# A change to a kernel

A Trainium2 kernel in raw Bass. Each change is traced through the code before it is run; then its result is given, and at the end why.

## The inputs

From the reference program:

~~~python
D_MODEL = 1024
BATCH = 1
SEQ = 512
DEPTH = 2
A_HEADS = 4
A_DK = 128
A_DV = 128
A_KD = A_HEADS * A_DK
A_WIDTH = A_HEADS * A_DV
A_CHUNK = 64
B_Q_HEADS = 8
B_KV_HEADS = 2
B_HEAD_DIM = 64
B_WIDTH = B_Q_HEADS * B_HEAD_DIM
B_KV_WIDTH = B_KV_HEADS * B_HEAD_DIM
WINDOW = 128
ROPE_DIM = B_HEAD_DIM // 4
ROPE_THETA = 500000.0
AB_IN_WIDTH = 2 * A_KD + 2 * A_WIDTH + B_WIDTH + 2 * B_KV_WIDTH
AB_OUT_WIDTH = A_WIDTH + B_WIDTH
POOL_WINDOWS = (2, 4, 8, 16)
POOL_GROUPS = 4
POOL_GROUP = D_MODEL // POOL_GROUPS
D_FF = 2816
CONV_WIDTH = 3
N_EVEN = (DEPTH + 1) // 2
N_ODD = DEPTH // 2
ALPHA = (2.0 * DEPTH) ** 0.25
BETA = (8.0 * DEPTH) ** -0.25
LN_EPS = 1e-5
RMS_EPS = 1e-6
F32 = jnp.float32
CTX_LEN = 256
GRID_W = 64
N_EVEN_2 = (DEPTH + 1) // 2
N_ODD_2 = DEPTH // 2
N_MOD = 6
EPS = 1e-6
MIX_WIDTH = D_MODEL
FOURIER_WIDTH = MIX_WIDTH // 2
FOURIER_GROUPS = 4
FOURIER_GROUP_DIM = FOURIER_WIDTH // FOURIER_GROUPS
GLA_HEADS = 4
GLA_DV = GLA_VAL_WIDTH // GLA_HEADS
def setup_inputs(seed=0):
    out = dict(first_inputs(seed))
    for name, value in second_inputs(seed + 1).items():
        if name != "x":
            out[name + "_2"] = value
    return out
def setup_inputs(seed=0):
    import zlib
    import numpy as np
    out = dict(_drawn_inputs(seed))
    spreads = {}
    factors = {'hgrn_norm_g': 8.0,
     'attn_sinks': 8.0,
     'pool_scale': 8.0,
     'ffn_conv_b': 8.0,
     'g_norm_mix_2': 3.739,
     'g_norm_ffn_2': 3.175,
     'g_norm_final_2': 2.723,
     'g_gla_out_2': 7.183,
     'g_q_2': 8.0,
     'g_k_2': 8.0,
     'b_ffn_conv_2': 3.739}
    for name, (base, spread) in spreads.items():
        noise = np.random.default_rng([zlib.crc32(name.encode()), seed]).standard_normal(out[name].shape)
        drawn = base * np.exp(spread * noise) if base else spread * noise
        out[name] = __import__('jax').numpy.asarray(drawn.astype(out[name].dtype))
    for name, factor in factors.items():
        out[name] = (out[name] * factor).astype(out[name].dtype)
    return out
~~~

## The kernel

This version passes the check below. Parts that the changes do not touch are left out, as marked.

~~~python
from contextlib import ExitStack, contextmanager
import numpy as np
import concourse.bass as bass
from concourse import mybir
F32 = mybir.dt.float32
F32R = mybir.dt.float32r
I32 = mybir.dt.int32
U8 = mybir.dt.uint8
ALU = mybir.AluOpType
ACT = mybir.ActivationFunctionType
AX = mybir.AxisListType
P = 128
D = 1024
KD = D // P
CTX, LAT = 256, 512
TALL = CTX + LAT
CHUNK = 128
LEVELS = 7
F_FF = 2816
# ... lines 20 to 25 stand in the diff
NEG = -1.0e30
TWO_PI = 2.0 * np.pi
LATS = slice(CTX, TALL)
HEAD_ORDER = [0, 2, 4, 6, 1, 3, 5, 7]
class Ticket:
    def __init__(self, counter, value, loop):
        self.counter, self.value, self.loop = counter, value, loop
class Counter:
    def __init__(self, name, sem):
        self.name, self.sem, self.value = name, sem, 0
class Loop:
    def __init__(self, index, count, strides):
        self.index, self.count, self.strides, self.closed = index, count, strides, False
class Program:
    def __init__(self, nc, ctx):
# ... lines 41 to 47 stand in the diff
        for t in tickets:
            if t is None:
                continue
            value = t.value
            if t.loop is not None and t.loop.closed:
                value += (t.loop.count - 1) * t.loop.strides.get(t.counter.name, 0)
            inside = t.loop is not None and not t.loop.closed
            key = (engine, t.counter.name, inside)
            if self.waited.get(key, -1) >= value:
                continue
            self.waited[key] = value
            if inside:
                value = self.engines[engine].snap(value + t.loop.index * t.loop.strides.get(t.counter.name, 0))
            due.append((t.counter.sem, value))
        for sem, value in due:
            self.engines[engine].wait_ge(sem, value)
    def previous(self, t):
        return Ticket(t.counter, t.value - t.loop.strides[t.counter.name], t.loop)
    def done(self, name, instruction, step=1):
        c = self.counters[name]
        instruction.then_inc(c.sem, step)
        c.value += step
        return Ticket(c, c.value, self.loop)
    def at(self, name):
        return Ticket(self.counters[name], self.counters[name].value, self.loop)
    def pe(self, instruction):
        return self.done("pe", instruction)
    def act(self, instruction):
        return self.done("act", instruction)
    def dve(self, instruction):
        return self.done("dve", instruction)
# ... lines 79 to 81 left out
    def repeat(self, count, **strides):
        start = {k: c.value for k, c in self.counters.items()}
        self.waited = {}
        with self.nc.Fori(0, count) as i:
            loop = self.loop = Loop(i, count, strides)
            yield i
        made = {k: c.value - start[k] for k, c in self.counters.items() if c.value != start[k]}
        assert made == strides, f"a pass of this loop adds {made}"
        loop.closed, self.loop, self.waited = True, None, {}
        for k, n in strides.items():
            self.counters[k].value += (count - 1) * n
class Kernel:
    def __init__(self, nc, ctx, ins, out):
        self.nc, self.ins, self.out = nc, ins, out
        self.p = Program(nc, ctx)
        self.slot = 0
# ... lines 98 to 100 left out
        sb = lambda name, shape, dt=F32: ctx.enter_context(nc.sbuf_tensor(name, shape, dt))
        self.x = sb("x", [P, KD, TALL])
        self.h_hi = sb("h_hi", [P, KD, TALL], F32R)
        self.h_lo = sb("h_lo", [P, KD, TALL], F32R)
# ... lines 105 to 107 left out
        self.ones = sb("ones", [P, P])
        self.ident = sb("ident", [P, P])
        self.mods1 = sb("mods1", [P, 2, NMOD])
        self.mods2 = sb("mods2", [P, 2, NMOD, 2])
        self.small = sb("small", [P, SMALL_COLS])
# ... lines 113 to 118 stand in the diff
        self.x_tile, self.sq_free, self.tmp_free = [None] * KD, [None, None], [None, None]
    def col(self, name, i=0, n=1):
        at = SMALL[name][0] + i
        return self.small[:, at:at + n]
    def load(self, dst, src, *after):
        p = self.p
        p.wait("sp", *after)
        return p.done("load", self.nc.sync.dma_start(dst, src), 16)
# ... lines 127 to 131 left out
    table, at = {}, 0
# ... lines 133 to 136 left out
SMALL, SMALL_COLS = _small_table()
# ... lines 138 to 140 left out
class Stream:
    def __init__(self, k, name, first, count, kt, hi, lo, tokens, token_major=False):
# ... lines 143 to 152 stand in the diff
        tile = n if isinstance(n, int) else k.nc.sync.snap(n + self.first)
        p.wait("sp", k.free_w[s])
        cols = self.kt * P
        return p.done(f"w{s}", k.nc.sync.dma_start(k.w_raw[s][:, 0:cols], self.dram(tile)), 16)
    def split(self, s, loaded):
        k, p = self.k, self.k.p
        cols = self.kt * P
        raw, hi, lo = (t[s][:, 0:cols] for t in (k.w_raw, k.w_hi, k.w_lo))
        p.wait("act", loaded, k.free_hl[s])
        high = p.act(k.nc.scalar.activation(hi, raw, ACT.Copy))
        p.wait("dve", high)
        low = p.dve(k.nc.vector.tensor_tensor(lo, raw, hi.bitcast(F32), ALU.subtract))
        k.free_w[s] = low
        return low
    def product(self, s, low, ps):
# ... lines 168 to 171 left out
        if self.token_major:
            first = 0 if self.tokens == TALL else CTX
# ... lines 174 to 179 left out
                                                stop=c == self.kt - 1 and n == 2)
        else:
# ... lines 182 to 187 stand in the diff
        k.free_hl[s] = product
        return product
    def step(self, n, s, consume, has_next, has_fetch):
        k, p = self.k, self.k.p
        ps = k.ps[:, 2 * s:2 * s + 2, :]
        product = self.product(s, self.low[s], ps)
        if has_next:
            self.low[1 - s] = self.split(1 - s, self.loaded[1 - s])
        if has_fetch:
# ... lines 197 to 202 stand in the diff
        self.loaded, self.low = [None, None], [None, None]
        s = self.s0 = k.slot
        self.loaded[s] = self.fetch(0, s)
        self.loaded[1 - s] = self.fetch(1, 1 - s) if self.count > 1 else None
        self.low[s] = self.split(s, self.loaded[s])
        self.loaded[s] = self.fetch(2, s) if self.count > 2 else None
    def run(self, consume, **strides):
# ... lines 210 to 215 stand in the diff
            for n in ns:
                self.step(n, s0 if n % 2 == 0 else 1 - s0, consume, n + 1 < count, n + 3 < count)
        passes = (count - 2 - 3) // 2
        if passes < 2:
            tiles(range(count))
# ... lines 221 to 237 stand in the diff
        self.load(self.small[:, :], ins["small"])
        self.load(self.ident[:, :], ins["ident"])
# ... lines 240 to 293 stand in the diff
        if block == 0:
            return self.mods1[:, layer, at]
        return self.mods2[:, layer, at, seg]
    def split(self, f, t0, tn, value, made):
        p, nc = self.p, self.nc
        hi, lo = self.h_hi[:, f, t0:t0 + tn], self.h_lo[:, f, t0:t0 + tn]
        p.wait("act", made)
        high = p.act(nc.scalar.activation(hi, value, ACT.Copy))
        p.wait("dve", high)
        return p.dve(nc.vector.tensor_tensor(lo, value, hi.bitcast(F32), ALU.subtract))
    def residual(self, block, layer, m, tokens, gate=None):
        x_ready = self.x_done
        def consume(n, s, ps, product):
            p, nc = self.p, self.nc
            p.wait("dve", product, x_ready if isinstance(n, int) else None)
# ... lines 309 to 317 left out
    def column_sum(self, src, t0, tn, bank, square):
        p, nc = self.p, self.nc
        p.wait("pe", self.ones_set, self.bank_free)
# ... lines 321 to 346 left out
        t0, tn = CTX, LAT
        mean = self.mean[:, 0:tn]
        summed = self.column_sum(self.x, t0, tn, 6, False)
        p.wait("dve", summed)
        p.wait("act", summed)
        made = self.bank_free = p.dve(nc.vector.tensor_scalar(mean, self.ps[:, 6, 0:tn], 1.0 / D, None, ALU.mult))
# ... lines 353 to 356 left out
        summed = self.column_sum(self.x, t0, tn, 7, True)
# ... lines 358 to 366 left out
    def modulate1(self, layer, m, plain=None):
        p, nc = self.p, self.nc
        for f in range(KD):
            x = self.x[:, f, LATS]
            h = self.tmp[f % 2][:, 0:LAT] if plain is None else plain[:, f, :]
            p.wait("act", self.x_tile[f], self.mods_made, self.tmp_free[f % 2], self.sq_free[f % 2])
# ... lines 373 to 381 left out
    def rms_modulate(self, layer, m, gain, tokens):
        p, nc = self.p, self.nc
        for t0, tn, bank in segments(tokens):
            gains = self.gain[:, bank, :]
            p.wait("dve", self.mods_made, self.gain_read)
            gained = p.dve(nc.vector.tensor_tensor(gains, self.mods2[:, layer, (m + 1) * KD:(m + 2) * KD, bank],
                                                   self.col(gain, layer * KD, KD), ALU.mult))
            summed = self.column_sum(self.x, t0, tn, 6 + bank, True)
            rstd = self.reciprocal_root(t0, tn, 6 + bank, summed, D, EPS)
            for f in range(KD):
# ... lines 392 to 394 left out
                p.wait("act", gained, scaled)
                made = p.act(nc.scalar.activation(h, h, ACT.Identity, scale=self.gain[:, bank, f:f + 1],
# ... lines 397 to 417 stand in the diff
                    return self.small[:, at + j:at + j + 1] if isinstance(j, int) else self.small[:, bass.ds(j + at, 1)]
                def bias(j, part):
                    at = base_b + layer * parts * FT + part * FT + half * FG
                    return self.small[:, at + j:at + j + 1] if isinstance(j, int) else self.small[:, bass.ds(j + at, 1)]
                def convolve(j, part, ps, product, kept):
                    out = conv[part]
                    shifts = ((2, 0), (1, 1), (0, 2)) if block == 0 else ((1, 0), (0, 1), (-1, 2))
                    p.wait("act", product, kept)
                    for t0, tn, bank in segments(tokens):
                        centre = next(tap for d, tap in shifts if d == 0)
                        first = p.act(nc.scalar.activation(out[:, t0:t0 + tn], ps[:, bank, 0:tn], ACT.Identity,
# ... lines 429 to 440 left out
                tall = slice(t_first, TALL)
                def consume(n, s, ps, product):
# ... lines 443 to 446 left out
                    if is_u:
                        made = convolve(j, 0, ps, product, up.kept.get("silu"))
                        p.wait("act", made, up.kept.get("gated"))
# ... lines 450 to 456 stand in the diff
                        made = convolve(j, 1, ps, product, up.kept.get("gated"))
                        p.wait("dve", made, up.kept["silu"], up.kept.get("low"))
                        gated = p.dve(nc.vector.tensor_tensor(g[:, tall], act[:, tall], conv[1][:, tall], ALU.mult))
                        read = made
                    else:
                        p.wait("dve", product, up.kept["silu"], up.kept.get("low"))
                        read = gated = p.dve(nc.vector.tensor_tensor(g[:, tall], act[:, tall], ps[:, 1, 0:LAT], ALU.mult))
# ... lines 464 to 467 left out
                    low = up.kept["low"] = p.dve(nc.vector.tensor_tensor(lo, g[:, tall], hi.bitcast(F32), ALU.subtract))
                    self.g_done = low
                    return (read,)
# ... lines 471 to 478 stand in the diff
        orig = up.step
        def step(n, s, c, has_next, has_fetch):
# ... lines 481 to 483 left out
        up.step = step
        up.run(consume, act=conv + 2, dve=2 * conv + 2)
    def keep(self, dst, tokens, scale=1.0, func=ACT.Copy):
        t_first = TALL - tokens
        def consume(n, s, ps, product):
            p, nc = self.p, self.nc
            p.wait("act", product, self.z_free if isinstance(n, int) else None)
            for t0, tn, bank in segments(tokens):
                at = dst[:, n if isinstance(n, int) else bass.ds(n, 1), t0 - t_first:t0 - t_first + tn]
                if not isinstance(n, int):
                    at = at.rearrange("p o t -> p (o t)")
                self.z_done = p.act(nc.scalar.activation(at, ps[:, bank, 0:tn], func, scale=scale))
            return (self.z_done,)
        return consume
    def keep_token_major(self, dst, tokens, n0=0):
        tiles = tokens // P
        def consume(n, s, ps, product):
            p, nc = self.p, self.nc
            p.wait("act", product, self.z_free)
            for b in range((tiles + 3) // 4):
                m = min(4, tiles - 4 * b)
                self.z_done = p.act(nc.scalar.activation(
                    dst[:, 4 * b:4 * b + m, (n0 + n) * P:(n0 + n + 1) * P],
                    ps[:, b, 0:m * P].rearrange("p (t f) -> p t f", f=P), ACT.Copy))
            return (self.z_done,)
        return consume
    def straight(self, name, first, count, kt, hi, lo, tokens, consume, token_major=False, **strides):
        st = Stream(self, name, first, count, kt, hi, lo, tokens, token_major)
        st.start(self.h_done)
        st.run(consume, **strides)
# ... lines 514 to 516 left out
        read = ready
# ... lines 518 to 541 left out
    def load_masks(self, masks, name, att, after):
# ... lines 543 to 545 left out
        loaded = self.load(wide, self.ins[name], after)
        p.wait("pool", loaded)
# ... lines 548 to 553 left out
        last = None
# ... lines 555 to 568 left out
    def even_mixer1(self):
        p, nc, ins = self.p, self.nc, self.ins
        self.z_free = None
# ... lines 572 to 583 stand in the diff
            self.straight("out1", 0, KD, KD, self.h_hi, self.h_lo, LAT, self.residual(0, 0, 2, LAT), dve=2)
    def hgrn(self, ins, z, v, z_done):
        p, nc = self.p, self.nc
        H, NC = 4, LAT // CHUNK
        W = H * LAT
        with ExitStack() as ctx:
            sb = lambda name, shape, dt=F32: ctx.enter_context(nc.sbuf_tensor(name, shape, dt))
            flat = lambda a, i: a[:, i:i + H, :].rearrange("p h t -> p (h t)")
            q, f, gate = flat(z, 0), flat(z, 4), flat(z, 8)
            k = sb("hk", [P, W])
# ... lines 594 to 602 stand in the diff
            loaded, zeroed = self.load_masks(masks, "masks1", att, None)
            raw, e, prob, one_less = (lb[:, i * H:(i + 1) * H] for i in range(4))
            p.wait("dve", self.consts)
            made = p.dve(nc.vector.tensor_tensor(e, self.col("lb_raw", 0, H), self.col("lb_raw", 0, H), ALU.subtract))
            p.wait("act", made, z_done)
# ... lines 608 to 616 left out
            p.wait("dve", z_done)
# ... lines 618 to 704 left out
        summed = self.sq_free[n % 2] = p.pe(nc.tensor.matmul(self.ps[:, bank, 0:tn], self.ones[:, :], t, start=True, stop=True))
# ... lines 706 to 713 left out
    def transposes(self, dst, src, units, made):
        p, nc = self.p, self.nc
        for b0 in range(0, len(units), 8):
            pair = (b0 // 8) % 2
            group = units[b0:b0 + 8]
            p.wait("pe", made, self.att_free[pair])
            rows_n = group[0][0].stop - group[0][0].start
            for i, (rows, cols) in enumerate(group):
                last = nc.tensor.matmul(self.ps[:, 4 + 2 * pair + i // 4, (i % 4) * P:(i % 4) * P + rows_n], src[rows, cols],
                                        self.ident[rows, rows], is_transpose=True, start=True, stop=True)
            last = p.pe(last)
            p.wait("act", last)
            n = len(group)
            got = self.ps[:, 4 + 2 * pair:6 + 2 * pair, :].rearrange("p b (i t) -> p (b i) t", t=P)[:, 0:n, 0:rows_n]
            self.att_free[pair] = self.evicted = p.act(nc.scalar.activation(dst[:, b0:b0 + n, 0:rows_n], got, ACT.Copy))
        return last
    def window_attention(self, ins, z, zk, v, z_done):
        p, nc = self.p, self.nc
        NB, QT, NQ = LAT // P, 4, 8
        with ExitStack() as ctx:
# ... lines 734 to 738 left out
            kk = sb("kk1", [P, 2, LAT])
            mask = sb("wmask", [P, 2 * P])
# ... lines 741 to 747 stand in the diff
            p.wait("dve", loaded, self.h_done)
            made = p.dve(nc.vector.tensor_copy(ang[:, :], pos_i[:, :]))
# ... lines 750 to 769 left out
            for j in range(QT + 1):
                x = z[:, 12 + j, :] if j < QT else zk[:, 0, :]
                bank = 4 + j % 2
                p.wait("pe", loaded, z_done, rotated[j - 2] if j > 1 else self.h_done)
# ... lines 774 to 847 left out
    def pool_mixer(self, layer):
        p, nc, ins = self.p, self.nc, self.ins
        with ExitStack() as ctx:
# ... lines 851 to 856 left out
            gated = p.dve(nc.vector.tensor_tensor(gate[:, :], self.mods1[:, layer, 2 * KD:3 * KD], self.col("pool_scale", 0, KD), ALU.mult))
            p.wait("dve", self.h_done, loaded)
# ... lines 859 to 880 left out
    def even_mixer2(self):
        p, nc, ins = self.p, self.nc, self.ins
# ... lines 883 to 906 stand in the diff
        done = None
        for g in range(4):
            p.wait("pe", loaded, z_done, done, self.att_free[0], self.att_free[1])
            for t in range(TALL // P):
                last = nc.tensor.matmul(self.ps[:, 4 + t // 2, (t % 2) * 256:(t % 2) * 256 + 256],
# ... lines 912 to 918 stand in the diff
                nt = tn // P
                for part in range(2):
# ... lines 921 to 923 left out
                                                stop=part == 1 and t == nt - 1)
            got = p.pe(last)
# ... lines 926 to 932 stand in the diff
        p, nc, ins = self.p, self.nc, self.ins
        T, H, NC = TALL, 4, TALL // CHUNK
        W = 2 * T
        with ExitStack() as ctx:
            sb = lambda name, shape, dt=F32: ctx.enter_context(nc.sbuf_tensor(name, shape, dt))
            flat = lambda i, n: z[:, i:i + n, :].rearrange("p h t -> p (h t)")
# ... lines 939 to 941 left out
            att = sb("gatt", [P, H * NC, P])
# ... lines 943 to 953 stand in the diff
            made = p.dve(nc.vector.tensor_scalar(q, q, 0.125, None, ALU.mult))
            free = made
            sums = []
            for d in range(2):
                p.wait("pe", loaded, free, self.h_done)
# ... lines 959 to 1055 left out
            for h in range(H):
# ... lines 1057 to 1067 left out
                for t0, tn, bank in segments(T):
# ... lines 1069 to 1078 left out
                    p.wait("dve", silu)
# ... lines 1080 to 1083 left out
    def attention(self):
        p, nc, ins = self.p, self.nc, self.ins
        T, NH, NKV, NT = TALL, 8, 2, LAT // P
        NS = T // P
        with ExitStack() as ctx:
# ... lines 1089 to 1097 left out
            self.load(cos[:, :], ins["cos2"], self.h_done)
            self.load(sin[:, :], ins["sin2"])
# ... lines 1100 to 1107 stand in the diff
                x, gain = (k[:, j, :], self.col("gk")) if j < NKV else (q[:, j - NKV, :], self.col("gq"))
                parts = [(t0, tn) for t0, tn, _ in segments(T)] if j < NKV else [(0, LAT)]
                for t0, tn in parts:
# ... lines 1111 to 1116 left out
                    if tn == LAT:
                        p.wait("pe", normed, loaded, rs_free if j else None)
                        got = p.pe(nc.tensor.matmul(self.ps[:, 6, :], rot[:, :], xs, start=True, stop=True))
                        p.wait("dve", got, loaded, roped)
# ... lines 1121 to 1123 left out
                        ready = roped = p.dve(nc.vector.tensor_tensor(xs, xs, turned[:, :], ALU.add))
# ... lines 1125 to 1176 left out
    def final_norm(self):
        p, nc = self.p, self.nc
        summed = self.column_sum(self.x, CTX, LAT, 6, True)
        rstd = self.reciprocal_root(CTX, LAT, 6, summed, D, EPS)
        p.wait("dve", rstd)
        for f in range(KD):
            x = self.x[:, f, LATS]
            made = p.dve(nc.vector.scalar_tensor_tensor(x, x, self.col("gfin", f), self.rstd[:, LATS], ALU.mult, ALU.mult))
            p.wait("sp", made)
            stored = p.done("store", nc.sync.dma_start(self.out[:, f, :], x), 16)
        p.wait("sp", stored)
def build(nc, ins, out):
    with ExitStack() as ctx:
# ... lines 1190 to 1209 stand in the diff
        k.rms_modulate(0, 3, "gffn", TALL)
        k.ffn(1, 0, TALL)
# ... lines 1212 to 1253 left out
    r, col = np.meshgrid(np.arange(LAT // 64), np.arange(64), indexing="ij")
# ... lines 1255 to 1258 left out
    per = np.zeros(64, np.float32)
# ... lines 1260 to 1262 left out
def tiles(w, pad=None):
    rows, cols = w.shape
    return w.reshape(rows // P, P, cols // P, P).transpose(2, 1, 0, 3).reshape(cols // P, P, (rows // P) * P)
def columns(a):
    return np.moveaxis(a.reshape(*a.shape[:-1], a.shape[-1] // P, P), -1, 0).reshape(P, -1)
def layout(inputs):
# ... lines 1269 to 1274 left out
    parts = {
# ... lines 1276 to 1282 left out
        "cb2": columns(g["b_ffn_conv_2"]), "inv_freq": c["inv_freq"],
        "sinks": np.broadcast_to(g["attn_sinks"][:, HEAD_ORDER], (P, 8)),
# ... lines 1285 to 1292 stand in the diff
    a["pool"] = np.concatenate([tiles(g["pool_w"][0, i]) for i in range(4)])
    for name, up, down in (("0", g["ffn_w_up"], g["ffn_w_down"]), ("1", g["w_ffn_up_2"], g["w_ffn_down_2"])):
        for layer in range(2):
# ... lines 1296 to 1303 left out
    a["qkv"] = tiles(g["w_qkv_2"][0])
# ... lines 1305 to 1311 left out
    ins = {n: nc.dram_tensor(f"in_{n}", v.shape, mybir.dt.from_np(v.dtype), kind="ExternalInput").ap()
           for n, v in arrays.items()}
# ... lines 1314 to 1317 left out
~~~

## The check

Each version is built for the chip and then run in the instruction-level simulator with its race detector on. The run must end, and the outputs must be finite and agree with the reference within bounds. A version can fail by a data race, a semaphore race, a deadlock, NaN or inf, wrong values, a read of memory that it has not written, or a refusal by the build. The simulator fills memory that was never written with NaN and refuses most reads of bytes that still belong to an earlier tile.

## Change 1, to the kernel above

~~~diff
--- before.py
+++ after.py
@@ -20,6 +20,9 @@
 FT = F_FF // P
 FG = FT // 2
 NMOD = 6 * KD
+JW = 192
+JOBS = 6 * D // JW
+SEG_OF = {1: 0, 2: 1}
 BANK = 512
 ALPHA = 4.0 ** 0.25
 LN_EPS, RMS_EPS, EPS = 1e-5, 1e-6, 1e-6
@@ -41,7 +44,7 @@
         self.nc, self.loop, self.waited = nc, None, {}
         self.engines = {"pe": nc.tensor, "act": nc.scalar, "dve": nc.vector, "pool": nc.gpsimd, "sp": nc.sync}
         self.counters = {}
-        for name in ("pe", "act", "dve", "pool", "w0", "w1", "m0", "m1", "load", "store", "early"):
+        for name in ("pe", "act", "dve", "pool", "w0", "w1", "m0", "m1", "load", "store", "r0", "r1"):
             self.counters[name] = Counter(name, ctx.enter_context(nc.semaphore(f"done_{name}")))
     def wait(self, engine, *tickets):
         due = []
@@ -113,6 +116,11 @@
         self.mean = sb("mean", [P, LAT])
         self.rstd = sb("rstd", [P, TALL])
         self.gain = sb("gain", [P, 2, KD])
+        self.c_act = sb("c_act", [P, 3 * KD])
+        self.turn = sb("turn", [NMOD, 2, P])
+        self.rows = nc.dram_tensor("mod_rows", (4, 2, 6 * D), F32, kind="Internal").ap()
+        self.modulations_done = []
+        self.turn_read = self.columns_read = None
         self.tmp = [sb(f"tmp{i}", [P, LAT]) for i in range(2)]
         self.ps = ctx.enter_context(nc.psum_tensor("ps", [P, 8, BANK], F32))
         self.x_done = self.h_done = self.gain_read = self.bank_free = self.mods_made = None
@@ -143,10 +151,17 @@
         self.k, self.source, self.first, self.count, self.kt = k, k.ins[name], first, count, kt
         self.hi, self.lo, self.tokens, self.token_major = hi, lo, tokens, token_major
         self.kept = {}
+        self.jobs = None
     def dram(self, n):
         if isinstance(n, int):
             return self.source[n + self.first, :, :]
         return self.source[bass.ds(n, 1), :, :].rearrange("o p c -> (o p) c")
+    def host(self, jobs):
+        self.jobs, self.job0, self.pending = jobs, 1 if self.count > KD else 0, False
+        jobs.start(self.k.slot if self.job0 == 0 else 1 - self.k.slot)
+        return self
+    def hosted(self, n):
+        return not isinstance(n, int) or self.job0 <= n < self.job0 + self.jobs.count
     def fetch(self, n, where):
         k, p = self.k, self.k.p
         s = where
@@ -182,6 +197,7 @@
             for c in range(self.kt):
                 for n, (a, b) in enumerate(((wh, self.hi), (wh, self.lo), (wl, self.hi))):
                     for t0, tn, bank in segments(self.tokens):
+                        t0 -= TALL - b.shape[2]
                         last = nc.tensor.matmul(ps[:, bank, 0:tn], a[:, c, :], b[:, c, t0:t0 + tn],
                                                 start=c == 0 and n == 0, stop=c == self.kt - 1 and n == 2)
         product = p.pe(last)
@@ -197,6 +213,13 @@
             self.loaded[1 - s] = self.fetch(n + 3, 1 - s)
         k.free_ps[s] = list(consume(n, s, ps, product))
         self.ready = ()
+        if self.jobs is not None:
+            j = n - self.job0
+            if self.pending:
+                self.jobs.reduce(j - 1, 1 - s)
+            self.pending = self.hosted(n)
+            if self.pending:
+                self.jobs.compute(j, s)
     def start(self, *ready):
         k = self.k
         self.ready = ready
@@ -210,6 +233,10 @@
         k, p = self.k, self.k.p
         s0, count = self.s0, self.count
         total = {"pe": 2, "act": 2, "dve": 2, "w0": 16, "w1": 16}
+        if self.jobs is not None:
+            nv = len(self.jobs.vectors)
+            for name, n in (("pe", 2), ("act", 2), ("dve", 2 * nv * KD), ("m0", 16), ("m1", 16), ("r0", 16), ("r1", 16)):
+                total[name] = total.get(name, 0) + n
         for name, n in strides.items():
             total[name] = total.get(name, 0) + n
         def tiles(ns):
@@ -221,17 +248,93 @@
         else:
             tiles(range(2))
             with p.repeat(passes, **total) as i:
-                carry = lambda t: Ticket(t.counter, t.value, p.loop)
+                carry = lambda t: t and Ticket(t.counter, t.value, p.loop)
                 k.free_hl = [carry(t) for t in k.free_hl]
                 k.free_w = [carry(t) for t in k.free_w]
                 k.free_ps = [[carry(t) for t in ts] for ts in k.free_ps]
                 self.low = [carry(t) for t in self.low]
                 self.loaded = [carry(t) for t in self.loaded]
                 self.kept = {name: carry(t) for name, t in self.kept.items()}
+                if self.jobs is not None:
+                    self.jobs.kept = {name: carry(t) for name, t in self.jobs.kept.items()}
+                    self.jobs.made = carry(self.jobs.made)
                 for u in range(2):
                     self.step(i * 2 + (2 + u), s0 if u == 0 else 1 - s0, consume, True, True)
             tiles(range(2 + 2 * passes, count))
+        if self.jobs is not None:
+            if self.pending:
+                self.jobs.reduce(count - 1 - self.job0, s0 if count % 2 else 1 - s0)
+            k.modulations_done = self.jobs.read_all()
         k.slot = s0 if count % 2 == 0 else 1 - s0
+class Space:
+    def __init__(self, k, ctx, name):
+        sb = lambda n, shape: ctx.enter_context(k.nc.sbuf_tensor(f"{n}_{name}", shape, F32))
+        self.k = k
+        self.raw = [sb(f"m_raw{s}", [P, KD, JW]) for s in range(2)]
+        self.acc = [sb(f"m_acc{s}", [P, 2, JW]) for s in range(2)]
+        self.row = [sb(f"m_row{s}", [1, 2, JW]) for s in range(2)]
+class Modulations:
+    def __init__(self, space, block, layer, first, count, vectors):
+        k = space.k
+        self.k, self.block, self.layer, self.first, self.count, self.vectors = k, block, layer, first, count, vectors
+        nv = len(vectors)
+        self.raw = space.raw
+        self.acc, self.row = ([t[:, 0:nv, :] for t in ts] for ts in (space.acc, space.row))
+        self.kept = {"stored0": k.p.at("r0"), "stored1": k.p.at("r1")}
+        self.after = list(k.modulations_done)
+    def fetch(self, j, s, *after):
+        k, p = self.k, self.k.p
+        first = (self.layer * JOBS) + self.first
+        src = k.ins["ada_w" if self.block == 0 else "w_mod"]
+        if isinstance(j, int):
+            at = src[first + j, :, :]
+        else:
+            at = src[bass.ds(k.nc.sync.snap(j + first), 1), :, :].rearrange("o p c -> (o p) c")
+        p.wait("sp", *after)
+        self.kept[f"loaded{s}"] = p.done(f"m{s}", k.nc.sync.dma_start(
+            self.raw[s][:, :, :].rearrange("p k n -> p (k n)"), at), 16)
+    def start(self, s0, *after):
+        self.fetch(0, s0, *self.after, *after)
+        self.fetch(1, 1 - s0)
+    def compute(self, j, s):
+        k, p, nc = self.k, self.k.p, self.k.nc
+        static = isinstance(j, int)
+        p.wait("dve", self.kept[f"loaded{s}"], self.kept[f"stored{s}"], k.c_done if static else None)
+        made = [None] * len(self.vectors)
+        for kk in range(KD):
+            for i, v in enumerate(self.vectors):
+                c = k.c_act[:, v * KD + kk:v * KD + kk + 1]
+                w, acc = self.raw[s][:, kk, :], self.acc[s][:, i, :]
+                if kk == 0:
+                    made[i] = p.dve(nc.vector.tensor_scalar(acc, w, c, None, ALU.mult))
+                else:
+                    p.wait("dve", made[i])
+                    made[i] = p.dve(nc.vector.scalar_tensor_tensor(acc, w, c, acc, ALU.mult, ALU.add))
+        self.made = made[-1]
+        if not static or j + 2 < self.count:
+            self.fetch(j + 2, s, self.made)
+    def reduce(self, j, s):
+        k, p, nc = self.k, self.k.p, self.k.nc
+        p.wait("pe", self.made, self.kept[f"stored{s}"], k.ones_set if isinstance(j, int) else None)
+        for i in range(len(self.vectors)):
+            last = nc.tensor.matmul(k.ps[0:1, 4 + s, i * JW:(i + 1) * JW], k.ones[:, 0:1], self.acc[s][:, i, :],
+                                    start=True, stop=True)
+        summed = p.pe(last)
+        p.wait("act", summed, self.kept[f"stored{s}"])
+        n = len(self.vectors) * JW
+        row = self.row[s][:, :, :].rearrange("p v n -> p (v n)")
+        read = p.act(nc.scalar.activation(row, k.ps[0:1, 4 + s, 0:n], ACT.Copy))
+        rows = k.rows[self.block * 2 + self.layer, :, :].rearrange("v (j n) -> v j n", n=JW)[0:len(self.vectors)]
+        if isinstance(j, int):
+            out = rows[:, self.first + j, :]
+        else:
+            out = rows[:, bass.ds(nc.gpsimd.snap(j + self.first), 1), :].rearrange("v o n -> v (o n)")
+        p.wait("pool", read)
+        self.kept[f"stored{s}"] = p.done(
+            f"r{s}", nc.gpsimd.dma_start(out.unsqueeze(0), self.row[s][:, :, :]), 16)
+        self.stores = [self.kept["stored0"], self.kept["stored1"]]
+    def read_all(self):
+        return [self.made, *self.stores]
 class Stages(Kernel):
     def constants(self):
         p, nc, ins = self.p, self.nc, self.ins
@@ -240,54 +343,43 @@
         self.load(self.x[:, :, LATS], ins["x"])
         self.consts = self.load(self.x[:, :, 0:CTX], ins["ctx"])
         self.ones_set = p.pool(nc.gpsimd.memset(self.ones[:, :], 1.0))
-    def conditioning(self, ctx):
-        p, nc = self.p, self.nc
-        per = 4
-        raw = [ctx.enter_context(nc.sbuf_tensor(f"m_raw{i}", [P, per, KD, P], F32)) for i in range(2)]
-        c = ctx.enter_context(nc.sbuf_tensor("c_act", [P, 3, KD], F32))
+    def condition_start(self):
+        p, nc = self.p, self.nc
         p.wait("act", self.consts)
-        silu = p.act(nc.scalar.activation(c[:, :, :].rearrange("p a k -> p (a k)"), self.col("c1", 0, 24), ACT.Silu))
-        p.wait("pe", silu)
-        state = {"read": [None, None], "freed": [None, None]}
-        for block, (name, ncol, c0) in enumerate((("ada_w", 1, 0), ("w_mod", 2, 1))):
-            src = self.ins[name]
-            loads = 2 * NMOD // per
-            mods = (self.mods1 if block == 0 else self.mods2)
-            flat = mods[:, :, :].rearrange("p l m -> p (l m)") if block == 0 else \
-                mods[:, :, :, :].rearrange("p l m c -> p (l m) c")
-            def one(n, s):
-                if not isinstance(n, int):
-                    n = nc.sync.snap(n)
-                p.wait("sp", state["read"][s])
-                at = src[n, :, :] if isinstance(n, int) else src[bass.ds(n, 1), :, :].rearrange("o p c -> (o p) c")
-                loaded = p.done(f"m{s}", nc.sync.dma_start(raw[s][:, :, :, :].rearrange("p f k n -> p (f k n)"), at), 16)
-                p.wait("pe", loaded, state["freed"][s])
-                for f in range(per):
-                    for kk in range(KD):
-                        last = nc.tensor.matmul(self.ps[:, s, f * ncol:(f + 1) * ncol], raw[s][:, f, kk, :],
-                                                c[:, c0:c0 + ncol, kk], start=kk == 0, stop=kk == KD - 1)
-                product = state["read"][s] = p.pe(last)
-                p.wait("dve", product)
-                where = slice(n * per, (n + 1) * per) if isinstance(n, int) else bass.ds(n * per, per)
-                bias = self.small[:, SMALL["ada_b" if block == 0 else "mod_b"][0]:][:, where]
-                acc = self.ps[:, s, 0:per * ncol]
-                if block == 0:
-                    made = nc.vector.tensor_tensor(flat[:, where], acc, bias, ALU.add)
-                else:
-                    made = nc.vector.tensor_tensor(flat[:, where, :], acc.rearrange("p (f c) -> p f c", c=2),
-                                                   bias.unsqueeze(2).to_broadcast([P, per, 2]), ALU.add)
-                state["freed"][s] = p.dve(made)
-            one(0, 0)
-            one(1, 1)
-            with p.repeat(loads // 2 - 1, pe=2, dve=2, m0=16, m1=16) as i:
-                state = {key: [Ticket(t.counter, t.value, p.loop) for t in ts] for key, ts in state.items()}
-                for u in range(2):
-                    one(i * 2 + (2 + u), u)
-            self.mods_made = state["freed"][1]
-            p.wait("dve", self.mods_made)
-            for m in (KD, 4 * KD):
-                part = mods[:, :, m:m + KD] if block == 0 else mods[:, :, m:m + KD, :].rearrange("p l m c -> p l (m c)")
-                self.mods_made = p.dve(nc.vector.tensor_scalar(part, part, 1.0, None, ALU.add))
+        self.c_done = p.act(nc.scalar.activation(self.c_act[:, :], self.col("c1", 0, 3 * KD), ACT.Silu))
+        with ExitStack() as ctx:
+            jobs = Modulations(Space(self, ctx, "start"), 0, 0, 0, JOBS // 2 - 1, [0])
+            jobs.start(0)
+            for n in range(jobs.count):
+                jobs.compute(n, n % 2)
+                jobs.reduce(n, n % 2)
+            self.modulations_done = jobs.read_all()
+        self.columns_of(0, 0, [0], 0, 2 * KD)
+    def columns_of(self, block, layer, vectors, f0, f1):
+        p, nc = self.p, self.nc
+        n, nv = f1 - f0, len(vectors)
+        turn, mods = self.turn, self.mods1 if block == 0 else self.mods2
+        rows = self.rows[block * 2 + layer, :, :].rearrange("v (f c) -> v f c", c=P)
+        for v in range(nv):
+            p.wait("sp", *self.modulations_done, self.turn_read)
+            loaded = p.done("load", nc.sync.dma_start(turn[0:n, v, :], rows[v, f0:f1, :]), 16)
+        p.wait("pe", loaded, self.columns_read)
+        for v in range(nv):
+            last = nc.tensor.matmul(self.ps[:, 7, v * n:(v + 1) * n], turn[0:n, v, :], self.ident[0:n, 0:n],
+                                    is_transpose=True, start=True, stop=True)
+        self.turn_read = p.pe(last)
+        p.wait("dve", self.turn_read, self.consts)
+        bias = self.col("ada_b" if block == 0 else "mod_b", layer * NMOD + f0, n)
+        for v in range(nv):
+            out = mods[:, layer, f0:f1] if block == 0 else mods[:, layer, f0:f1, SEG_OF[vectors[v]]]
+            made = p.dve(nc.vector.tensor_tensor(out, self.ps[:, 7, v * n:(v + 1) * n], bias, ALU.add))
+        self.columns_read = self.mods_made = made
+        p.wait("dve", made)
+        for m in (KD, 4 * KD):
+            if f0 <= m < f1:
+                for v in range(nv):
+                    out = mods[:, layer, m:m + KD] if block == 0 else mods[:, layer, m:m + KD, SEG_OF[vectors[v]]]
+                    self.mods_made = p.dve(nc.vector.tensor_scalar(out, out, 1.0, None, ALU.add))
     def mod(self, block, layer, m, f, seg=1):
         at = m * KD + f if isinstance(f, int) else f + m * KD
         at = slice(at, at + 1) if isinstance(at, int) else bass.ds(at, 1)
@@ -397,21 +489,24 @@
                                                   bias=self.mod(1, layer, m, f, seg=bank)))
                 self.h_done = self.tmp_free[f % 2] = self.split(f, t0, tn, h, made)
         self.gain_read = made
-    def ffn(self, block, layer, tokens):
+    def ffn(self, block, layer, tokens, hosting=None):
         p, nc = self.p, self.nc
         with ExitStack() as ctx:
             sb = lambda name, shape, dt=F32: ctx.enter_context(nc.sbuf_tensor(f"{name}_{block}{layer}", shape, dt))
-            t_first = 0 if tokens == TALL else CTX
-            g_hi, g_lo = sb("g_hi", [P, FG, TALL], F32R), sb("g_lo", [P, FG, TALL], F32R)
+            t_first = TALL - tokens
+            g_hi, g_lo = sb("g_hi", [P, FG, tokens], F32R), sb("g_lo", [P, FG, tokens], F32R)
             conv = [sb("conv_u", [P, TALL]), sb("conv_v", [P, TALL])]
             act = sb("silu_u", [P, TALL])
             g = sb("gated", [P, TALL])
+            self.job_space = Space(self, ctx, f"{block}{layer}") if hosting else None
             cw, cb, parts = ("fcw", "fcb", 1) if block == 0 else ("cw2", "cb2", 2)
             base_w, base_b = SMALL[cw][0], SMALL[cb][0]
             down_done = self.h_done
             for half in range(2):
                 up = Stream(self, f"up{block}{layer}", half * 2 * FG, 2 * FG, KD, self.h_hi, self.h_lo, tokens)
                 up.start(self.h_done)
+                if hosting:
+                    up.host(hosting.pop(0)(self.job_space))
                 def taps(j, part, tap):
                     width = parts * 3 * FT
                     at = base_w + layer * width + (part * 3 + tap) * FT + half * FG
@@ -450,7 +545,7 @@
                         up.kept["silu"] = p.act(nc.scalar.activation(act[:, tall], conv[0][:, tall], ACT.Silu))
                         return (made,)
                     where = j if isinstance(j, int) else bass.ds(j, 1)
-                    hi, lo = g_hi[:, where, tall], g_lo[:, where, tall]
+                    hi, lo = g_hi[:, where, :], g_lo[:, where, :]
                     if not isinstance(j, int):
                         hi, lo = hi.rearrange("p o t -> p (o t)"), lo.rearrange("p o t -> p (o t)")
                     if block == 1:
@@ -471,8 +566,12 @@
                 self.run_pairs(up, consume, block, tokens)
                 down = Stream(self, f"down{block}{layer}", half * KD, KD, FG, g_hi, g_lo, tokens)
                 down.start(self.g_done)
+                if hosting:
+                    down.host(hosting.pop(0)(self.job_space))
                 down.run(self.residual(block, layer, 5, tokens))
                 down_done = self.free_hl[1 - self.slot]
+                if half == 1 and hosting:
+                    hosting.pop(0)()
     def run_pairs(self, up, consume, block, tokens):
         n_seg = len(segments(tokens))
         conv = n_seg * (1 if block == 0 else 2)
@@ -572,12 +671,19 @@
         NC = LAT // CHUNK
         with ExitStack() as ctx:
             sb = lambda name, shape, dt=F32: ctx.enter_context(nc.sbuf_tensor(name, shape, dt))
-            z = sb("z1", [P, 16, LAT])
-            zk = sb("zk1", [P, 1, LAT])
+            z = sb("z1", [P, 22, LAT])
             v = sb("v1", [P, NC, 5 * P])
-            self.straight("in1", 0, 16, KD, self.h_hi, self.h_lo, LAT, self.keep(z, LAT), act=2)
-            self.straight("in1", 16, 1, KD, self.h_hi, self.h_lo, LAT, self.keep(zk, LAT))
-            self.straight("in1", 17, 5, KD, self.h_hi, self.h_lo, LAT, self.keep_token_major(v, LAT), token_major=True)
+            with ExitStack() as inner:
+                st = Stream(self, "in1", 0, 22, KD, self.h_hi, self.h_lo, LAT)
+                st.start(self.h_done)
+                st.host(Modulations(Space(self, inner, "in1"), 0, 0, JOBS // 2 - 1, JOBS // 2 + 1, [0]))
+                st.run(self.keep(z, LAT), act=2)
+                self.columns_of(0, 0, [0], 2 * KD, NMOD)
+            for f in range(5):
+                units = [(slice(0, P), slice(t * P, (t + 1) * P)) for t in range(NC)]
+                self.transposes(v[:, :, f * P:(f + 1) * P], z[:, 17 + f, :], units, self.z_done)
+            self.z_done = self.evicted
+            zk = z[:, 16:17, :]
             z_done = self.z_done
             self.hgrn(ins, z, v, z_done)
             self.window_attention(ins, z, zk, v, z_done)
@@ -594,9 +700,9 @@
             b = sb("hb", [P, W])
             comb = sb("hcomb", [P, W])
             att = sb("hatt", [P, H * NC, P])
-            kd_t = sb("hkdt", [P, H * NC, P])
+            kd_t = flat(z, 18).rearrange("p (n c) -> p n c", c=P)
             state = f.rearrange("p (h c v) -> p h c v", h=H, c=NC)
-            reset = sb("hreset", [P, LAT])
+            reset = self.mean
             masks = sb("hmasks", [P, LEVELS + 1, P], U8)
             lb = sb("hlb", [P, 4 * H])
             loaded = self.load(reset[:, :], ins["reset1"])
@@ -741,7 +847,7 @@
             s = sb("scores1", [P, NQ, 2 * P])
             pt = sb("probs1t", [P, 2 * NQ, P])
             m, rs, es = sb("wm", [P, NQ]), sb("wrs", [P, NQ]), sb("wes", [P, NQ])
-            o = sb("wo", [P, QT, LAT])
+            o = z[:, 8:12, :]
             self.load(rot[:, :, :], ins["rot1"], self.h_done)
             self.load(mask[:, :], ins["wmask"])
             loaded = self.load(pos_i[:, :], ins["positions"].to_broadcast([P, LAT]))
@@ -883,24 +989,28 @@
         T = TALL
         with ExitStack() as ctx:
             sb = lambda name, shape, dt=F32: ctx.enter_context(nc.sbuf_tensor(name, shape, dt))
+            v = sb("v2", [P, T // P, 4 * P])
             z = sb("z2", [P, 9, T])
-            v = sb("v2", [P, T // P, 4 * P])
-            self.z_free = self.h_done
-            self.straight("in2", 0, 9, KD, self.h_hi, self.h_lo, T, self.keep(z, T), act=4)
-            self.straight("in2", 9, 4, KD, self.h_hi, self.h_lo, T, self.keep_token_major(v, T), token_major=True)
             with ExitStack() as inner:
-                u = inner.enter_context(nc.sbuf_tensor("u2", [P, 4, T], F32))
-                self.straight("in2", 13, 4, KD, self.h_hi, self.h_lo, T, self.keep(u, T))
-                self.fourier(inner, u, self.z_done)
+                more = inner.enter_context(nc.sbuf_tensor("z2more", [P, 8, T], F32))
+                self.z_free = self.h_done
+                self.straight("in2", 0, 9, KD, self.h_hi, self.h_lo, T, self.keep(z, T), act=4)
+                self.straight("in2", 9, 8, KD, self.h_hi, self.h_lo, T, self.keep(more, T), act=4)
+                z_done = self.z_done
+                for f in range(4):
+                    units = [(slice(0, P), slice(t * P, (t + 1) * P)) for t in range(T // P)]
+                    self.transposes(v[:, :, f * P:(f + 1) * P], more[:, f, :], units, z_done)
+                self.z_free = self.evicted
+                self.fourier(inner, more, z_done)
             self.gla(z, v)
             self.straight("out2", 0, KD, KD, self.h_hi, self.h_lo, T, self.residual(1, 0, 2, T), dve=4)
-    def fourier(self, ctx, u, z_done):
+    def fourier(self, ctx, more, z_done):
         p, nc, ins = self.p, self.nc, self.ins
         sb = lambda name, shape, dt=F32: ctx.enter_context(nc.sbuf_tensor(name, shape, dt))
         feat = sb("dft_f", [P, 2 * P])
         lat, con = sb("dft_lat", [P, 2, LAT // P, LAT]), sb("dft_ctx", [P, 2, CTX // P, CTX])
-        a = sb("dft_a", [P, TALL // P, 2 * P])
-        f = sb("dft_o", [P, TALL])
+        a = more[:, 0:2, :].rearrange("p k t -> p (k t)").rearrange("p (t c) -> p t c", c=2 * P)
+        f, u = more[:, 2, :], more[:, 4:8, :]
         self.load(feat[:, :], ins["dft_f"], self.z_free)
         self.load(lat[:, :, :, :], ins["dft_lat"])
         loaded = self.load(con[:, :, :, :], ins["dft_ctx"])
@@ -912,7 +1022,7 @@
                                         u[:, g, t * P:(t + 1) * P], feat[:, :], start=True, stop=True)
             got = p.pe(last)
             p.wait("act", got, done)
-            rows = p.act(nc.scalar.activation(a[:, :, :], self.ps[:, 4:7, :].rearrange("p b (i c) -> p (b i) c", c=2 * P), ACT.Copy))
+            rows = p.act(nc.scalar.activation(a, self.ps[:, 4:7, :].rearrange("p b (i c) -> p (b i) c", c=2 * P), ACT.Copy))
             p.wait("pe", rows)
             for t0, tn, bank in segments(TALL):
                 basis = con if bank == 0 else lat
@@ -926,7 +1036,7 @@
             p.wait("act", got, done)
             p.act(nc.scalar.activation(f[:, 0:CTX], self.ps[:, 4, 0:CTX], ACT.Copy))
             made = p.act(nc.scalar.activation(f[:, CTX:TALL], self.ps[:, 5, 0:LAT], ACT.Copy))
-            done = self.split(g, 0, TALL, f[:, :], made)
+            done = self.split(g, 0, TALL, f, made)
         self.h_done = done
         self.att_free = [done, done]
     def gla(self, z, v):
@@ -943,11 +1053,11 @@
             kd_t = [sb(f"gkdt{d}", [P, 2 * NC, P]) for d in range(2)]
             masks = sb("gmasks", [P, 2 * LEVELS + 1, P], U8)
             reset = sb("greset", [P, T])
-            wg = sb("gwg", [16, 4, P])
+            wg = self.tmp[0][0:16, :].rearrange("p (f c) -> p f c", c=P)
             ends = sb("gends", [P, 2, 2 * NC])
             loga = comb
             start = self.h_done
-            self.load(wg[:, :, :], ins["w_gate"], start)
+            self.load(wg, ins["w_gate"], start)
             self.load(reset[:, :], ins["reset2"])
             loaded, zeroed = self.load_masks(masks, "masks2", att, start)
             p.wait("dve", start)
@@ -1100,8 +1210,13 @@
             loaded = self.load(rot[:, :], ins["rot2"])
             self.straight("qkv", 0, 8, KD, self.h_hi, self.h_lo, LAT, self.keep(q, LAT), act=2)
             self.straight("qkv", 8, 2, KD, self.h_hi, self.h_lo, T, self.keep(k, T), act=4)
-            self.straight("qkv", 10, 2, KD, self.h_hi, self.h_lo, T, self.keep_token_major(v, T), token_major=True)
+            vf = s[:, 0, 0:2, :]
+            self.straight("qkv", 10, 2, KD, self.h_hi, self.h_lo, T, self.keep(vf, T))
             z_done = self.z_done
+            for f in range(2):
+                units = [(slice(0, P), slice(t * P, (t + 1) * P)) for t in range(NS)]
+                self.transposes(v[:, :, f * P:(f + 1) * P], vf[:, f, :], units, z_done)
+            z_done = self.evicted
             h_read = self.free_hl[1 - self.slot]
             roped = None
             for j in range(NKV + NH):
@@ -1190,20 +1305,30 @@
         k = Stages(nc, ctx, ins, out)
         k.att_free, k.rstd_free, k.z_free = [None, None], None, None
         k.constants()
-        with ExitStack() as early:
-            k.conditioning(early)
+        k.condition_start()
         k.x_tile = [k.consts] * KD
         k.x_done = k.consts
         k.modulate1(0, 0)
         k.even_mixer1()
         k.layer_norm(0)
         k.modulate1(0, 3)
-        k.ffn(0, 0, LAT)
+        half = JOBS // 2
+        k.ffn(0, 0, LAT, [
+            lambda space: Modulations(space, 0, 1, 0, half + 1, [0]),
+            lambda space: Modulations(space, 1, 0, 0, KD, [1, 2]),
+            lambda space: Modulations(space, 0, 1, half - 1, half + 1, [0]),
+            lambda space: Modulations(space, 1, 0, KD, KD, [1, 2]),
+            lambda: k.columns_of(0, 1, [0], 0, NMOD)])
         k.layer_norm(1)
         k.pool_mixer(1)
         k.layer_norm(2)
         k.modulate1(1, 3)
-        k.ffn(0, 1, LAT)
+        k.ffn(0, 1, LAT, [
+            lambda space: Modulations(space, 1, 1, 0, half + 1, [1, 2]),
+            lambda space: Modulations(space, 1, 0, 2 * KD, KD, [1, 2]),
+            lambda space: Modulations(space, 1, 1, half - 1, half + 1, [1, 2]),
+            lambda space: Modulations(space, 1, 0, 3 * KD, KD, [1, 2]),
+            lambda: (k.columns_of(1, 0, [1, 2], 0, NMOD), k.columns_of(1, 1, [1, 2], 0, NMOD))])
         k.layer_norm(3)
         k.rms_modulate(0, 0, "gmix", TALL)
         k.even_mixer2()
@@ -1285,8 +1410,8 @@
     }
     a["small"] = np.concatenate([parts[n] for n in SMALL], 1)
     for name, w in (("ada_w", g["ada_w"]), ("w_mod", g["w_mod_2"])):
-        t = np.concatenate([tiles(w[0]), tiles(w[1])])
-        a[name] = t.reshape(-1, 4, P, D).transpose(0, 2, 1, 3).reshape(-1, P, 4 * D)
+        t = w.reshape(2, KD, P, JOBS, JW).transpose(0, 3, 2, 1, 4).reshape(2 * JOBS, P, KD * JW)
+        a[name] = np.concatenate([t, np.zeros((2, P, KD * JW), np.float32)])
     w = g["ab_w_in"][0]
     a["in1"] = tiles(np.concatenate([w[:, 0:1024], w[:, 1536:2048], w[:, 2048:2816], w[:, 1024:1536]], 1))
     a["out1"] = tiles(g["ab_w_out"][0])
~~~

### Trace

1. The diff in its order.
- Constants: JW=192, JOBS=6·1024/192=32, SEG_OF. Counters: "early" goes, "r0" and "r1" come.
- Kernel: new `c_act`, `turn` [48,2,128], DRAM `rows` (4,2,6144).
- Stream: `host`, `hosted`, hosted work in `step`, extra loop strides, carried job tickets, a shifted `t0` in `product`.
- `Space`: two `m_raw` [128,8,192], two `m_acc`, two `m_row`. `Modulations`: fetch (sp, m0/m1), compute (DVE), reduce (PE bank 4+s, ACT, Pool store on r0/r1), `read_all`.
- `conditioning` is replaced by `condition_start` and `columns_of` (bank 7).
- `ffn`: narrower `g_hi`/`g_lo`, a Space, hosted streams.
- `even_mixer1`: z with 22 tiles, a hosted in1 stream, V by transposes. `hgrn`: `kd_t` in z, `reset` in `mean`. Window attention: `o` in z.
- `even_mixer2`, `fourier`, `gla`, `attention`: buffers folded, V by transposes.
- `build` lists the jobs; `layout` makes 2·32+2 blocks per weight, the last two zero.

2. Startup. `jobs.count` is 32//2-1=15, covering columns 0..2879; `columns_of(0,0,[0],0,2*KD)` needs 0..2047. Job 0 uses slot 0, job 1 slot 1, and job 14 slot 0. The static guard `j + 2 < self.count` stops fetches at job 14, and every load is met by `kept[f"loaded{s}"]`. `made[i]` links each accumulation on DVE. `columns_of` waits for both stores on sp before it reads `rows`. This part closes.

3. PSUM in hosted jobs. The stream slots use banks 0-3 and a reduction uses bank 4 or 5; two vectors take 384 fp32, below 512. PE waits for `stored{s}` before rewriting bank 4+s. That store followed `p.wait("pool", read)`, so the ACT read is over. `acc[s]` is protected by the same wait in `compute`. M=1 with `ones[:,0:1]` writes one partition and no sum spans two matmuls. Closed.

4. Loop arithmetic for in1. Its count is 22, so `job0`=1 and `passes`=(22-5)//2=8. Static n=0 has no job; n=1 runs job 0 in slot 1-s0; the loop runs n=2..17, which are jobs 1..16; static 18..21 have none, and n=18 reduces job 16. The job count is 17, so each is computed and reduced once.
Strides per pass: DVE 2·1·8=16 more, PE 2, ACT 2, m0, m1, r0 and r1 16 each, matching two computes and two reduces.
On pass 0, slot s0 waits for the load of job 1. On pass 1 the carried ticket adds 16 and meets job 3. On pass 7 the two slots meet jobs 15 and 16. The store tickets step likewise. The counts close.

5. What does the loop fetch at its end? `if not static or j + 2 < self.count:` is always true for a dynamic j. Job 15 issues `fetch(17, s)` and job 16 issues `fetch(18, 1-s)`. The source index is 15+17=32 and 15+18=33, inside 66 blocks, and for layer 1 it ends at 65, inside the padding. No source access leaves the tensor. These transfers are nevertheless real: each writes 8·192·4=6144 bytes per partition into `m_raw0` or `m_raw1`.

6. Who waits for those two transfers? Their tickets go into `kept["loaded0"]` and `kept["loaded1"]`. Only `compute` reads those entries, and there is no later compute in this object, because `hosted(18)` is false: 1 <= 18 < 18 fails. `read_all` is `return [self.made, *self.stores]`, with no load ticket. `made` is the DVE result that released the buffer to the transfer, so it precedes the transfer's completion and says nothing of it.
`columns_of(0,0,[0],2*KD,NMOD)` waits for `modulations_done` and its own "load" ticket. No other printed line waits on m0 or m1 before the next Modulations.

7. Can sp queue order serve instead? The later DMAs from sp start after the two fetches, but the Trainium skill's DMA page says that completion is not FIFO per issuing engine, and that a completion semaphore is the ordering a kernel has. So sp's queue order alone does not cover them.

8. What happens to their bytes? `Space(self, inner, "in1")` ends with `inner`, after `columns_of`. `even_mixer1` keeps only z and v, which were allocated before the Space. `hgrn` then allocates; its first printed buffer is `k = sb("hk", [P, W])`, 2048·4=8192 bytes, then `hb`. The Space takes 2·6144 raw bytes first, so on reusing the freed range `hk` covers all of `m_raw0` and the start of `m_raw1`.
The printed DVE wait there is `p.wait("dve", z_done)`, where `z_done` is the ACT ticket `evicted`. It follows PE transposes that follow keeps and the column load, none of which waits on m0/m1. The lines writing `hk` are left out, but a buffer of hgrn must be written before use, and the ticket it could wait on is not handed to it.
Thus no printed wait on m0 or m1 orders a write by an engine to the reused bytes after the DMA write to the old buffer.

9. Does the same gap stand where allocation does not matter? In `ffn(0,0)` one `job_space` serves four Modulations. The first up stream has 22 tiles and 17 jobs, so on the same stream geometry it ends with fetches 17 and 18 into `raw[0]` and `raw[1]`. `down.host` then calls `jobs.start`, whose `self.fetch(0, s0, *self.after, *after)` waits for `made` and stores only, and `self.fetch(1, 1 - s0)` adds none. Each DMA writes the same `raw` bytes as an earlier excess fetch: a write-write pair with no wait on m0 or m1. The later m-wait demands the full cumulative count, so it sees both complete. This shows the same missing wait without any address assumption.

10. The down stream: 8 tiles give `job0`=0 and `passes`=1, so it is fully static and the guard holds; no excess. The coverage closes: layer 1 takes 0..16 and 15..31, w_mod layer 0 four runs of 8.

11. `columns_of` and banks. After in1, PE waits for the column load, which follows the stores and hence the last ACT read of bank 4 or 5; the V transposes come later on PE. Bank 7 is read by DVE before the layer norm's `bank_free`, a later DVE ticket. Closed.

12. Folds. `g_hi` has 512 columns, so `t0 -= TALL - b.shape[2]` turns 256 into 0; `h_hi` keeps shift 0. `kd_t` takes z tiles 18..21, 4·512=16·128, whose V sources PE has read before `evicted`. `a` in `more` takes tiles 0..1, 1536=6·256, and `z_free` covers the V reads. `wg` is 512 wide in `tmp[0]` behind `start`. `self.mean` has no printed earlier use than layer_norm(0). The remaining writers are in omitted lines.

13. Forecast. Shapes, strides and indices appear to build, and the excess transfers carry data that no job consumes, so values alone would likely survive a benign schedule. The first fault is the unwaited prefetch into `m_raw` after in1, met in hgrn when the bytes are reused, then again by overlapping fetches in `ffn`. Both lack a wait on m0 or m1 before the bytes are written again, so a data race is the likely first failure.

Verdict before the run: it fails with a data race (chance of passing: 13 in 100).

### Result

The version failed with a semaphore race.

~~~text
SemaphoreRace: PE (I-1081) waits for semaphore $108 done_load >= 96, which can be met by SP (I-1079) (incremented it to 96) and also by SP (I-1123) (incremented it to 128): on hardware the wait may pass after either.
~~~

## Trying a fix

`constants` issues four loads, bringing `done_load` to 64. The startup `columns_of` makes 80 and the one after in1 makes 96: SP I-1079, which PE I-1081 awaits. `hgrn` then loads `reset1` (112) and, through `load_masks`, `masks1` (128, I-1123) with no `after`. Neither is ordered after PE's wait or after the counted load's completion, so their increments can fill the count of 96 early. The new `columns_of` call, with `p.wait("pe", loaded, self.columns_read)`, sets it off. SP must pass PE's read before any later load. Waiting in `columns_of` covers all its calls, while tickets on the `hgrn` loads would cover one. Steps 6 to 9 found a separate point, changed here too: `read_all` omits the last `loaded0` and `loaded1`.

~~~diff
--- before.py
+++ after.py
@@ -335,5 +335,5 @@
         self.stores = [self.kept["stored0"], self.kept["stored1"]]
     def read_all(self):
-        return [self.made, *self.stores]
+        return [self.made, *self.stores, self.kept["loaded0"], self.kept["loaded1"]]
 class Stages(Kernel):
     def constants(self):
@@ -369,4 +369,5 @@
                                     is_transpose=True, start=True, stop=True)
         self.turn_read = p.pe(last)
+        p.wait("sp", self.turn_read)
         p.wait("dve", self.turn_read, self.consts)
         bias = self.col("ada_b" if block == 0 else "mod_b", layer * NMOD + f0, n)
~~~

`turn_read` follows PE's load wait, so every later `done_load` increment is ordered after it. The added tickets make SP wait for both excess fetches before the column load or the next job's fetch; closed-loop tickets resolve to their last pass. Neither wait depends on a later SP instruction, so no deadlock should arise, and no count or allocation changes. The remaining risk is a second fault in the folded buffers or in left-out lines, which the first one hid. Chance of passing: 77 in 100.

The patched version passed the check.

The run confirms that the `done_load` race is gone; the patched version was not run on a chip. The SP wait is a cure. Later SP transfers can no longer be in flight together with the column load and its transposes. "SP must pass PE's read" is too strong: waiting for `loaded` would also order the increments. That I-1123 is the `masks1` load is only likely, since `load_masks` has left-out lines. The `read_all` hunk was not tested alone.

## Why change 1 failed

An increment that a `>=` wait did not count is safe when ordered after the wait or after the increments counted; here I-1123 was neither. The message and the Trainium skill's DMA page give the ground: two transfers in flight on one semaphore can let a wait pass early. On a chip PE could transpose stale bytes in `turn`. Before the change no column load existed, and the printed wait on the first `hgrn` loads, `p.wait("pool", loaded)`, was for the last load issued by then.

The trace in hindsight. Step 11 went wrong. It rightly placed the V transposes later on PE, but it took PE's wait as proof that the column load had landed, and closed `columns_of` without asking who else increments "load" while PE waits. Step 7 cited the rule that completion is not FIFO per issuing engine, but used it only on m0 and m1.

The trace's own finding, the unwaited `fetch(17, s)` and `fetch(18, 1-s)`, gets its wait from the `read_all` hunk in the patched version. No run reported it, so the pass does not prove that hunk was needed; the order in which SP issues its DMAs does not order their writes. Step 13's forecast that it would be the first failure, reported as a data race, was false. Step 8's exact overlap with `hk` was assumed from allocation order.

To carry over. When a change adds a DMA on a completion counter that other loads share, list the later increments of that counter and check that each is ordered, directly or through other waits, after the wait that does not count it or after the increments which that wait counts.
